# A change to a kernel

A Trainium2 kernel in Tile. Each change is traced through the code before it is run; then its result is given, and at the end why.

## The inputs

From the reference program:

~~~python
D_MODEL = 1024
BATCH = 1
SEQ = 512
DEPTH = 2
ATTN_WIDTH = D_MODEL // 2
HEAD_DIM = 64
N_ATTN_HEADS = ATTN_WIDTH // HEAD_DIM
CONV_WIDTH = D_MODEL - ATTN_WIDTH
CONV_K = 3
DILATED_BRANCHES = ((128, 1), (512, 4), (2048, 16))
BLOCK = 128
D_FF = 2816
N_SUB = 3
N_MOD = 3
IN_COLS = 3 * ATTN_WIDTH + 3 * CONV_WIDTH
EPS = 1e-6
NEG = -1e30
kernel_name = "hymba_dilated_attn_shortconv_macaron"
_drawn_inputs = setup_inputs
def setup_inputs(seed: int = 0) -> dict:
    key = jax.random.key(seed)
    ks = jax.random.split(key, 14)
    D = D_MODEL
    nrm = jax.random.normal
    return {
        "x": nrm(ks[0], (BATCH, SEQ, D), jnp.float32),
        "c": nrm(ks[1], (BATCH, D), jnp.float32),
        "w_ada": nrm(ks[2], (DEPTH, D, N_SUB * N_MOD * D), jnp.float32) * (0.5 * D ** -0.5),
        "b_ada": nrm(ks[3], (DEPTH, N_SUB * N_MOD * D), jnp.float32) * 0.02,
        "norm_g": 1.0 + 0.02 * nrm(ks[4], (DEPTH, N_SUB, D), jnp.float32),
        "w_in": nrm(ks[5], (DEPTH, D, IN_COLS), jnp.float32) * D ** -0.5,
        "q_norm_g": 1.0 + 0.02 * nrm(ks[6], (DEPTH, HEAD_DIM), jnp.float32),
        "k_norm_g": 1.0 + 0.02 * nrm(ks[7], (DEPTH, HEAD_DIM), jnp.float32),
        "conv_w": nrm(ks[8], (DEPTH, CONV_K, CONV_WIDTH), jnp.float32) * CONV_K ** -0.5,
        "conv_b": nrm(ks[9], (DEPTH, CONV_WIDTH), jnp.float32) * 0.02,
        "w_out": nrm(ks[10], (DEPTH, D, D), jnp.float32) * D ** -0.5,
        "ffn_w1": nrm(ks[11], (DEPTH, 2, D, 2 * D_FF), jnp.float32) * D ** -0.5,
        "ffn_w2": nrm(ks[12], (DEPTH, 2, D_FF, D), jnp.float32) * D_FF ** -0.5,
    }
def setup_inputs(seed=0):
    import zlib
    import numpy as np
    out = dict(_drawn_inputs(seed))
    spreads = {}
    factors = {'norm_g': 3.993, 'q_norm_g': 34.151, 'k_norm_g': 34.321, 'conv_b': 29.23}
    for name, (base, spread) in spreads.items():
        noise = np.random.default_rng([zlib.crc32(name.encode()), seed]).standard_normal(out[name].shape)
        drawn = base * np.exp(spread * noise) if base else spread * noise
        out[name] = __import__('jax').numpy.asarray(drawn.astype(out[name].dtype))
    for name, factor in factors.items():
        out[name] = (out[name] * factor).astype(out[name].dtype)
    return out
~~~

## The kernel

This version passes the check below. Parts that the changes do not touch are left out, as marked.

~~~python
import math
from contextlib import ExitStack, nullcontext
import numpy as np
import concourse.bass as bass
import concourse.tile as tile
from concourse import mybir
from concourse._compat import with_exitstack
F32 = mybir.dt.float32
F32R = mybir.dt.float32r
BF16 = mybir.dt.bfloat16
I32 = mybir.dt.int32
AF = mybir.ActivationFunctionType
ALU = mybir.AluOpType
AX = mybir.AxisListType
D = 1024
S = 512
DEPTH = 2
KD = D // 128
HEADS = 8
HD = 64
DFF = 2816
NF = DFF // 128
EPS = 1e-6
NEG = -1e30
NP = NF // 2
PARTS = ((0, 4), (4, 4), (8, 3))
MIXER = (("heads", 0), ("heads", 1), ("conv", 0), ("heads", 2), ("heads", 3), ("conv", 1), ("conv", 2), ("conv", 3))
SUMMED = 1536
ROOTED = 2560
DRAINED = 3328
PACE = 768
LATER = 2048
AHEAD = 2
LOADED = 2
MOVING = {2: 0, 1: 1, 3: 2, 5: 3, 7: 4, 6: 5, 4: 6}
SPLIT = 3
HALVES = (slice(0, 256), slice(256, 512))
def _units(t):
    for l in range(DEPTH):
        for s in range(3):
            if s == 1:
                for kind, n in MIXER:
                    if kind == "heads":
                        for u in range(4):
                            yield ("qkv", l, n, u), t["w_qkv"][l, n, u], 768
                    else:
                        for c in (2, 1, 0):
                            yield ("gcu", l, n, c), t["w_gcu"][l, n, c], D
                for j in range(KD):
                    yield ("out", l, j), t["w_out"][l, j], D
                continue
            which = s // 2
            for group in _ffn_order():
                for u in group:
                    if u[0] == "part":
                        p = u[1]
                        for j in range(KD):
                            src = t["w2a"][l, which, p, j] if p < 2 else t["w2b"][l, which, j]
                            yield ("w2", l, which, p, j), src, 2 * PARTS[p][1] * 128
                    else:
                        yield ("w1", l, which, *u), t["w1"][l, which, u[0]], D
def _ffn_order():
    order = [[(0, 1), (0, 2)], [(1, 1), (1, 2)], [(2, 1)], [(2, 2)]]
    order += [[u] for u in ((0, 5), (1, 5), (2, 5), (0, 6), (1, 6), (0, 7), (0, 4), (0, 3), (1, 7), (2, 6), (1, 4),
                            (1, 3))]
    ends = [p0 + n - 1 for p0, n in PARTS]
    for n in range(3, NP + 1):
        if n < NP:
            order += [[(n, p)] for p in (1, 2, 5)]
        order += [[(n - 1, 7)]]
        if n < NP:
            order += [[(n, 6)]]
        order += [[(n - 1, p)] for p in (4, 3)]
        if n - 1 in ends:
            order += [[("part", ends.index(n - 1))]]
    return order
@with_exitstack
def trunk(ctx: ExitStack, tc: tile.TileContext, t: dict):
    nc = tc.nc
    PSUM = bass.MemoryType.PSUM
    base = ctx.enter_context(tc.tile_pool(name="base", bufs=1))
    wp = ctx.enter_context(tc.tile_pool(name="wp", bufs=1))
    tmp = ctx.enter_context(tc.tile_pool(name="tmp", bufs=1))
    psum = ctx.enter_context(tc.tile_pool(name="psum", bufs=1, space=PSUM))
    def acc_bank():
        return psum.tile([128, 512], F32, name="acc", tag="acc", bufs=6)
    def tp_bank(dt=F32):
        return psum.tile([128, 512], dt, name="tp", tag="tp", bufs=2)
    s_bank = acc_bank
    def half_kb(name):
        return tmp.tile([128, S], F32, name=name, tag="ev", bufs=7)
    def sums():
        return tmp.tile([128, S], F32, name="ssq", tag="ssq", bufs=1)
    cb = base.tile([128, D], F32, name="cb")
    x = [base.tile([128, S], F32, name=f"x{j}") for j in range(KD)]
    par = base.tile([128, t["par"].shape[1]], F32, name="par")
    b_ada = par[:, 0:144].rearrange("p (l s m j) -> p l s m j", l=DEPTH, s=3, m=3)
# ... lines 98 to 100 left out
    ident = base.tile([128, 128], F32, name="ident")
    mask = base.tile([128, 512], F32, name="mask")
    identr = base.tile([128, 128], F32R, name="identr")
    ones = base.tile([128, 1], F32, name="ones")
    nc.vector.memset(ones, 1.0)
    row = base.tile([1, 128], F32, name="row")
    nc.vector.memset(row, 1.0)
    qkg = base.tile([128, DEPTH, 4, HD], F32, name="qkg")
    def late_constants():
        nc.sync.dma_start(mask, t["mask"])
        nc.sync.dma_start(qkg.rearrange("p l q h -> p (l q h)"), t["qkg"].to_broadcast([128, DEPTH * 4 * HD]))
        nc.vector.tensor_copy(identr, ident)
        for l in range(DEPTH):
            nc.vector.tensor_scalar(qkg[:, l, 0:2], qkg[:, l, 0:2], HD ** -0.5, None, op0=ALU.mult)
    def raw_tile():
        return wp.tile([128, 1024], F32, name="raw", tag="raw", bufs=6)
    def load(src, n=1024):
        raw = raw_tile()[:, :n]
        nc.sync.dma_start(raw, src)
        return raw
    def halves(key, raw, n=1024):
        pool, bufs = place.get(key, (wp, 4))
        hi = pool.tile([128, 1024], F32R, name="whi", tag="whi", bufs=bufs)[:, :n]
        lo = pool.tile([128, 1024], F32R, name="wlo", tag="wlo", bufs=bufs)[:, :n]
        nc.scalar.activation(hi, raw, AF.Copy)
        nc.vector.tensor_tensor(out=lo, in0=raw, in1=hi.bitcast(F32), op=ALU.subtract)
        return hi, lo
    order = list(_units(t))
    loaded, fetched = [], []
    blocks = {}
    sum_pool = []
    def negated(out, v):
        nc.scalar.activation(out, v, AF.Copy, scale=-1.0)
    def add_block(out, src):
        nc.gpsimd.dma_start(out, src, accum_op=ALU.add)
    def load_unit(key, src, n):
        if key[0] != "w1":
            return load(src, n)
        b11, b12, b21, b22 = (src[b] for b in range(4))
        pair, which = key[:4], key[4]
        if which == 1:
            a = sum_pool[0].tile([128, 1024], F32, name="sum", tag="sum", bufs=3)
            nc.sync.dma_start(a, b11)
            blocks[pair] = {"sum": a}
            return a
        if which in (2, 4):
            return load(b12 if which == 2 else b22)
        if which == 5:
            s = load(b21)
            add_block(s, b22)
            blocks[pair]["lower"] = s
            lower_added(pair)
            return s
        return None
    def lower_added(pair):
        b = blocks[pair]
        if "negated" in b and "lower" in b:
            add_block(b["sum"], b["lower"])
    def split_unit(key, raw, src, n):
        if key[0] != "w1":
            return halves(key, raw, n)
        pair, which = key[:4], key[4]
        b = blocks[pair]
        if which == 1:
            out = halves(key, raw)
            negated(raw, raw)
            b["negated"] = True
            lower_added(pair)
            return out
        if which == 6:
            a = b["sum"]
            out = halves(key, a)
            b["third"] = raw_tile()
            negated(b["third"], a)
            add_block(b["third"], src[3])
            negated(a, a)
            add_block(a, src[1])
            return out
        if which == 7:
            raw = b["third"]
        elif which == 3:
            raw = blocks.pop(pair)["sum"]
        return halves(key, raw)
    place = {}
    def fetch(upto):
        for i in range(len(loaded), min(upto + LOADED, len(order))):
            loaded.append(load_unit(*order[i]))
        for i in range(len(fetched), min(upto, len(order))):
            key, src, n = order[i]
            fetched.append(split_unit(key, loaded[i], src, n))
            loaded[i] = None
    used = [0]
    def weights(*key):
        i = used[0]
        used[0] += 1
        assert order[i][0] == key, (order[i][0], key)
        fetch(i + 1 + AHEAD)
        return fetched[i]
    steps = []
    def after(columns, step):
        steps.append([columns, step])
    def tick(columns):
        if steps:
            steps[0][0] -= columns
            while steps and steps[0][0] <= 0:
                over, step = steps.pop(0)
                step()
                if steps:
                    steps[0][0] += over
    def flush():
        while steps:
            steps.pop(0)[1]()
    def bulk(out, a, b, first, last):
        product(out, a, b, first, last)
        tick(out.shape[-1])
    def product(out, a, b, first, last):
        nc.tensor.matmul(out, a[0], b[0], start=first, stop=False)
        nc.tensor.matmul(out, a[0], b[1], start=False, stop=False)
        nc.tensor.matmul(out, a[1], b[0], start=False, stop=last)
    def shared_bulk(out, a, b, first):
        for i, (p, q) in enumerate(((a[0], b[0]), (a[0], b[1]), (a[1], b[0]))):
            nc.tensor.matmul(out, p, q, start=first and i == 0, stop=i == 2, skip_group_check=True)
        tick(out.shape[-1])
    mods = {}
    def mod_tile(l, s):
        raw = base.tile([128, 3, KD], F32, name=f"mod{l}{s}")
        fin = base.tile([128, 3, KD], F32, name=f"fin{l}{s}")
        mods[l, s] = raw, fin
        return raw, fin
    def ada_load(l, s, m, j):
        w = wp.tile([128, D], F32, name="ada", tag="ada", bufs=2)
        nc.sync.dma_start(w, t["w_ada"][l, (s * 3 + m) * KD + j])
        return w
    def ada_job(w, l, s, m, j):
        raw, _ = mods[l, s]
        nc.vector.scalar_tensor_tensor(w, w, 1.0, cb, op0=ALU.mult, op1=ALU.mult,
                                       accum_out=raw[:, m, j:j + 1])
    def ada_norm(l, s, j, raw=None):
        fin = mods[l, s][1]
        raw = mods[l, s][0][:, 0:2, j] if raw is None else raw
        nc.vector.tensor_tensor(out=fin[:, 0:2, j], in0=raw, in1=b_ada[:, l, s, 0:2, j], op=ALU.add)
        nc.vector.scalar_tensor_tensor(fin[:, 1, j], fin[:, 1, j], 1.0, norm_g[:, l, s, j],
                                       op0=ALU.add, op1=ALU.mult)
    def ada_gate(l, s):
        raw, fin = mods[l, s]
        nc.vector.tensor_tensor(out=fin[:, 2], in0=raw[:, 2], in1=b_ada[:, l, s, 2], op=ALU.add)
        if s != 1:
            nc.vector.tensor_scalar(fin[:, 2], fin[:, 2], 0.5, None, op0=ALU.mult)
    jobs = []
    ended = []
    ready = []
    def next_job(n=1):
        for _ in range(n):
            if jobs:
                fetch_job(2)
                f, args = jobs.pop(0)
                w = ready.pop(0)
                with tc.issue_after(ended[0].ins) if ended else nullcontext():
                    f(*w, *args)
    def fetch_job(n):
        for f, args in jobs[len(ready):n]:
            ready.append([ada_load(*args)] if f is ada_job else [])
    def later(l, s):
        def gate(l, s):
            for j in range(KD):
                jobs.append((ada_job, (l, s, 2, j)))
            jobs.append((ada_gate, (l, s)))
        def norm(l, s):
            mod_tile(l, s)
            for j in range(KD):
                for m in range(2):
                    jobs.append((ada_job, (l, s, m, j)))
            jobs.append((ada_norm, (l, s, slice(0, KD))))
# ... lines 274 to 283 left out
    def rsqrt(ss, n, inv):
        def small(dt=F32):
            return tmp.tile([128, 8], dt, name="sm", tag="sm", bufs=24)[:, :n]
        def product(p, q):
            o = small()
            nc.vector.tensor_tensor(out=o, in0=p, in1=q, op=ALU.mult)
            return o
        def line(p, k, c, dt=F32):
            o = small(dt)
            nc.vector.tensor_scalar(o, p, k, c, op0=ALU.mult, op1=ALU.add)
            return o
        def joined(p, c, q, op):
            o = small()
            nc.vector.scalar_tensor_tensor(o, p, c, q, op0=op, op1=ALU.mult)
            return o
        a = line(ss, inv, EPS)
        y = line(a.bitcast(I32), -0.5, float(0x5F1FFFF9), I32).bitcast(F32)
        k = 0.703952253
        y = joined(joined(product(y, y), -k, a, ALU.mult), k * 2.38924456, y, ALU.add)
        e = product(product(y, y), a)
        return joined(product(line(e, 0.375, -1.25), e), 1.875, y, ALU.add)
    def square(j, cols):
        sq = half_kb("sq")[:, :cols.stop - cols.start]
        nc.scalar.activation(sq, x[j][:, cols], AF.Square)
        return sq
    def squares(acc, j, cols):
        if j == 0:
            nc.scalar.activation(acc[:, cols], x[j][:, cols], AF.Square)
        else:
            nc.vector.tensor_tensor(out=acc[:, cols], in0=acc[:, cols], in1=square(j, cols), op=ALU.add)
    def inv_rms(parts, n):
        ss = tp_bank()
        for k, v in enumerate(parts):
            for i in range(n):
                nc.tensor.matmul(ss[:, i:i + 1], v[:, i * 128:(i + 1) * 128], ones, start=k == i == 0,
                                 stop=k == len(parts) - 1 and i == n - 1, skip_group_check=True)
        return rsqrt(ss[:, 0:n], n, 1.0 / D)
    def spread(r, rb=None):
        n = r.shape[-1]
        rb = tp_bank() if rb is None else rb
        for i in range(n):
            nc.tensor.transpose(rb[:, i * 128:(i + 1) * 128], r[:, i:i + 1].to_broadcast([128, 128]), ident)
        return rb[:, :n * 128]
    def new_h():
        two = [base.tile([128, 14 * S], F32R, name="h", tag="h", bufs=2) for _ in range(2)]
        return [two[k // 2][:, k % 2 * 7 * S:(k % 2 + 1) * 7 * S] for k in range(KD // 2)] + two
    def plain(h):
        hh = [h[k // 2][:, k % 2 * 1024:k % 2 * 1024 + 512] for k in range(KD)]
        hl = [h[k // 2][:, k % 2 * 1024 + 512:k % 2 * 1024 + 1024] for k in range(KD)]
        return hh, hl
    def moving(h, k, which):
        o = MOVING[which] * 512
        return h[k][:, o:o + 256], h[k][:, o + 256:o + 512]
    def scaled(z, l, s, rb, cols, j):
        nc.vector.scalar_tensor_tensor(z, x[j][:, cols], mods[l, s][1][:, 1, j:j + 1], rb, op0=ALU.mult, op1=ALU.mult)
    def shifted(hi, lo, l, s, z, j):
        shift = mods[l, s][1][:, 0, j:j + 1]
        nc.scalar.activation(hi, z, AF.Identity, bias=shift)
        nc.vector.scalar_tensor_tensor(lo, z, shift, hi.bitcast(F32), op0=ALU.add, op1=ALU.subtract)
    def modulate(h, l, s, rb, cols, j):
        hh, hl = plain(h)
        z = half_kb("z")[:, :cols.stop - cols.start]
        scaled(z, l, s, rb, cols, j)
        shifted(hh[j][:, cols], hl[j][:, cols], l, s, z, j)
    class Blocks:
        def __init__(self, l, s, h, pool, first):
            self.l, self.s, self.h, self.pool = l, s, h, pool
            self.first = [v.rearrange("p (k i n) -> p k i n", k=2, i=2) for v in first]
            self.late = {}
            self.made = set()
        def shift(self, out, z, j):
            nc.scalar.activation(out, z, AF.Identity, bias=mods[self.l, self.s][1][:, 0, j:j + 1])
        def early(self, rb, k):
            z = half_kb("z").rearrange("p (i n) -> p i n", i=2)
            v = self.first[k // 2][:, k % 2]
            for i, j in enumerate((2 * k + 1, 2 * k)):
                scaled(z[:, i], self.l, self.s, rb, HALVES[0], j)
                self.shift(v[:, i], z[:, i], j)
            to = self.h[k][:, 0:1024].rearrange("p (c i n) -> p c i n", c=2, i=2)
            split(to[:, :, 0], to[:, :, 1], v)
        def put(self, two, which, v):
            o = MOVING[which] * 512
            to = self.h[KD // 2 + two].rearrange("p (k c) -> p k c", k=2)[:, :, o:o + 512]
            split(to[:, :, 0:256], to[:, :, 256:512], v)
        def combine(self, out, a, b):
            nc.vector.tensor_tensor(out=out, in0=a, in1=b, op=ALU.subtract)
        def t1(self, rb, two):
            b12, b22 = [self.pool.tile([128, S], F32, name="tv", tag="tv", bufs=4)
                        .rearrange("p (k n) -> p k n", k=2) for _ in range(2)]
            t = half_kb("t").rearrange("p (k n) -> p k n", k=2)
            for i, v in enumerate((b12, b22)):
                for k in range(2):
                    j = 4 * two + 2 * k + i
                    scaled(v[:, k], self.l, self.s, rb, HALVES[1], j)
                    self.shift(v[:, k], v[:, k], j)
                if i == 0:
                    self.combine(t, b12, self.first[two][:, :, 1])
            self.put(two, 5, t)
            self.late[two] = b12, b22, t
            self.made.add((5, two))
        def t2(self, two):
            b12, b22, t = self.late[two]
            self.combine(t, b22, t)
            self.put(two, 6, t)
            self.made.add((6, two))
        def t3(self, two):
            b12, b22, t = self.late[two]
            self.combine(b12, b22, b12)
            self.put(two, 7, b12)
            self.made.add((7, two))
        def t4(self, two):
            b12, b22, t = self.late[two]
            self.combine(t, self.first[two][:, :, 0], t)
            self.put(two, 4, t)
            self.put(two, 3, b22)
            self.made.add((4, two))
            self.made.add((3, two))
    def split(hi, lo, v):
        nc.scalar.activation(hi, v, AF.Copy)
        return nc.vector.tensor_tensor(out=lo, in0=v, in1=hi.bitcast(F32), op=ALU.subtract)
    class Tail:
        blocks = []
        def __init__(self, l, s):
            self.l, self.s = l, s
            self.nl, self.ns = (l, s + 1) if s < 2 else (l + 1, 0)
            self.last = self.nl == DEPTH
            if not self.last:
                self.acc = sums()
                self.parts = {}
        def add(self, j, ps, cols, done):
            gate = mods[self.l, self.s][1][:, 2, j:j + 1]
            nc.vector.scalar_tensor_tensor(x[j][:, cols], ps, gate, x[j][:, cols], op0=ALU.mult, op1=ALU.add)
            if done and self.last:
                nc.sync.dma_start(t["out"][j][:, cols], x[j][:, cols])
            elif done and j < KD - SPLIT:
                squares(self.acc, j, cols)
            elif done:
                self.parts.setdefault(cols.start, [self.acc[:, cols]]).append(square(j, cols))
        def run(self, ks, key, done, pool=None, side_by_side=0):
            ws = {}
            n = len(ks)
            def products(ps, j, cols, which):
                for i in which:
                    a = [w[:, i * 128:(i + 1) * 128] for w in ws[j]]
                    bulk(ps, a, [v[:, cols] for v in ks[i]], i == 0, i == n - 1)
            def part(j, cols):
                ps = acc_bank()[:, :cols.stop - cols.start]
                products(ps, j, cols, range(n))
                self.add(j, ps, cols, done)
            full = KD - SPLIT if done else KD
            j0 = 0
            if side_by_side:
                banks = [acc_bank() for _ in range(2)]
                for j in range(2):
                    ws[j] = weights(*key, j)
                    products(banks[j], j, slice(0, S), range(n - side_by_side))
                for j in range(2):
                    products(banks[j], j, slice(0, S), range(n - side_by_side, n))
                    self.add(j, banks[j], slice(0, S), done)
                next_job(4)
                j0 = 2
            for j in range(j0, full):
                ws[j] = weights(*key, j)
                part(j, slice(0, S))
                next_job(2)
            if full == KD:
                return None
            for j in range(full, KD):
                ws[j] = weights(*key, j)
            fetch(used[0] + 4 - SPLIT)
            h = blocks = None
            if not self.last:
                h = new_h()
                blocks = Blocks(self.nl, self.ns, h, *pool()) if self.ns != 1 else None
            def norm(cols):
                r = []
                after(SUMMED, lambda: r.append(inv_rms(self.parts[cols.start], 2)))
                after(ROOTED, lambda: r.append(spread(r[0])))
                return r
            def change(half, rb):
                for j in range(KD):
                    modulate(h, self.nl, self.ns, rb, HALVES[half], j)
            r = None
            for cols in HALVES:
                for j in range(full, KD):
                    part(j, cols)
# ... lines 470 to 489 left out
    def evacuation(l, which, hid_pool):
        banks, sums_of = {}, {}
        hid = {}
        def silu(v):
            nc.scalar.activation(v, v, AF.Silu)
        def added(n, i, bank):
            v = sums_of[n, i]
            nc.vector.tensor_tensor(out=v, in0=bank, in1=v, op=ALU.add)
            return v
        def copied(n, i):
            sums_of[n, i] = half_kb("ev")
            nc.scalar.activation(sums_of[n, i], banks[n, "a"], AF.Copy)
        def hidden(n, half, gate, up):
            if n not in hid:
                hp = hid_pool[0]
                hid[n] = [hp.tile([128, 2, S], F32R, name=m, tag=m, bufs=PARTS[0][1]) for m in ("hidh", "hidl")]
            v = half_kb("hid")
            nc.vector.tensor_tensor(out=v, in0=up, in1=gate, op=ALU.mult)
            a, b = [z[:, :, HALVES[half]] for z in hid[n]]
            ended[:] = [split(a, b, v.rearrange("p (f n) -> p f n", f=2))]
        def done(n, p):
            if p == 1:
                copied(n, 1)
            elif p == 2:
                silu(added(n, 1, banks.pop((n, "b"))))
            elif p == 6:
                copied(n, 2)
            elif p == 7:
                copied(n, 3)
                added(n, 3, banks[n, "c"])
            elif p == 4:
                hidden(n, 0, sums_of.pop((n, 1)), banks.pop((n, "a")))
            elif p == 3:
                gate = added(n, 2, banks.pop((n, "c")))
                silu(gate)
                hidden(n, 1, gate, sums_of.pop((n, 3)))
                sums_of.pop((n, 2))
        return banks, done, hid
    BANKS = {1: "a", 6: "a", 7: "a", 4: "a", 2: "b", 5: "c", 3: "c"}
    class Feed:
        def __init__(self, l, which, h, group, banks):
            self.h, self.group, self.banks = h, group, banks
            self.opened = set()
            self.ws = []
            for n, p in group:
                self.ws.append(weights("w1", l, which, n, p))
                if p in (1, 2, 5):
                    banks[n, BANKS[p]] = acc_bank()
                    self.opened.add((n, p))
        def step(self, k):
            for (n, p), w in zip(self.group, self.ws):
                while p > 2 and (p, k // 2) not in Tail.blocks[0].made:
                    steps.pop(0)[1]()
                for f in range(2):
                    o = (f * 4 + k) * 128
                    shared_bulk(self.banks[n, BANKS[p]][:, f * 256:f * 256 + 256], [v[:, o:o + 128] for v in w],
                                moving(self.h, k, p), (n, p) in self.opened and k == f == 0)
    def feed(l, which, h, group, banks, done):
        f = Feed(l, which, h, group, banks)
        for k in range(KD // 2):
            f.step(k)
        for n, p in group:
            done(n, p)
    def ffn(l, s, h, carried, groups=()):
        which = s // 2
# ... lines 555 to 557 left out
        banks, done, hid = evacuation(l, which, pool)
        todo = _ffn_order()
        if groups:
            todo = todo[groups[1]:]
            groups[0](banks, done)
        while todo[0][0] != (0, 4):
            feed(l, which, h, todo.pop(0), banks, done)
        flush()
        carried.close()
        stack = ExitStack()
        pool.append(stack.enter_context(tc.tile_pool(name="hid", bufs=1)))
        for group in todo:
            if group[0][0] != "part":
                feed(l, which, h, group, banks, done)
                if s == l == 0 and group[0][0] < PARTS[0][1]:
                    next_job(group[0][1] in (7, 4, 3))
                else:
                    next_job(group[0][1] == 3)
                continue
            p = group[0][1]
            p0, np = PARTS[p]
            ks = [[z[:, f] for z in hid[n]] for n in range(p0, p0 + np) for f in range(2)]
            def room():
                hp = pool[0]
                return (stack.enter_context(tc.tile_pool(name="next", bufs=1)),
                        [hp.tile([128, D], F32, name="hva", tag=m, bufs=PARTS[0][1]) for m in ("hidh", "hidl")])
            out = tail.run(ks, ("w2", l, which, p), p == len(PARTS) - 1, room, 2 if p == len(PARTS) - 1 else 0)
        next_job(len(jobs))
        return out, stack
    def mixer(l, s, h):
        hh, hl = plain(h)
        spare = [z[:, 4 * S:] for z in h[:KD // 2]]
        turns = {"v": 0, "abb": 0}
        def spare_part(name, n):
            i = turns[name]
            turns[name] = (i + 1) % (12 if name == "v" else 6)
            per = 3 * S // n
            return spare[i // per + (0 if name == "v" else 2)][:, i % per * n:i % per * n + n]
        tail = Tail(l, s)
        with tc.tile_pool(name="mix", bufs=1) as mp:
            y = {}
            def project(g):
                ws = [weights("qkv", l, g, u) for u in range(4)]
                qk, v = [], []
                for pair in ((0, 1), (2, 3)):
# ... lines 603 to 611 left out
                    ss = tmp.tile([128, 8], F32, name="sm", tag="sm", bufs=24)
                    raw = []
                    for i, ps in enumerate(banks):
                        sq = mp.tile([128, 256], F32, name="qq", tag="qq", bufs=2)
# ... lines 616 to 620 left out
                        qn = mp.tile([128, 256], F32, name="qn", tag="qn", bufs=3).rearrange("p (a h) -> p a h", h=HD)
# ... lines 622 to 625 left out
                    for i, qn in enumerate(raw):
                        nc.vector.tensor_tensor(out=qn, in0=qn, op=ALU.mult,
                                                in1=r[:, 4 * i:4 * i + 4, None].to_broadcast([128, 4, HD]))
                        qt = mp.tile([128, 6, 2, HD], F32R, name="qk", tag="qk", bufs=4)
# ... lines 630 to 633 left out
            def attend(g, qk, v):
                y[g] = mp.tile([128, S], F32, name="ya", tag="y", bufs=8)
                stacks = [[None] * 3 for _ in range(2)]
                probs, moved = {}, {}
                def lift(i, n):
                    stacks[i][n] = stack(qk, i + 2 * n)
                def soften(b, i):
                    probs[b, i] = softmax(b, stacks[i])
                def turn(b, i):
                    half = b // 2
                    if b % 2 == 0:
                        moved[half, i] = [mp.tile([128, 4, 256], F32R, name=n, tag=n, bufs=2) for n in ("ph", "pl")]
# ... lines 646 to 653 left out
                def weigh(half, i):
                    ps = s_bank()[:, :256]
                    n = 2 * half + 2
                    for c in range(n):
                        for m, z in enumerate(moved[half, i]):
                            nc.tensor.matmul(ps, v[c][:, i], z[:, c], start=c == m == 0, stop=c == n - 1 and m == 1)
                    rows, others = slice(64 * i, 64 * i + 64), slice(64 - 64 * i, 128 - 64 * i)
                    out = y[g][rows, HALVES[half]]
                    nc.scalar.activation(out, ps[others], AF.Copy)
                    nc.vector.tensor_tensor(out=out, in0=ps[rows], in1=out, op=ALU.add)
# ... lines 664 to 671 left out
            def stack(qk, c):
                ps = tp_bank(F32R)
                for b in range(4):
                    nc.tensor.transpose(ps[:, b * 128:(b + 1) * 128], qk[b][:, c], identr)
                st = spare_part("abb", S)
                nc.scalar.activation(st, ps.bitcast(F32), AF.Copy)
                return st
            def softmax(b, stacks):
# ... lines 680 to 686 left out
                m = tmp.tile([128, 8], F32, name="sm", tag="sm", bufs=24)
# ... lines 688 to 693 left out
            def conv(j):
# ... lines 695 to 702 left out
                cu = mp.tile([128, S + 2], F32, name="cu", tag="cu", bufs=1)
# ... lines 704 to 706 left out
                yt = mp.tile([128, S], F32, name="yc", tag="y", bufs=8)
# ... lines 708 to 726 left out
        op = stack.enter_context(tc.tile_pool(name="out", bufs=1))
# ... lines 728 to 730 left out
    def first_tiles(pool):
        return [pool.tile([128, D], F32, name="hva", tag="hva", bufs=2) for _ in range(2)]
    def open_sums():
        sum_stack.append(ExitStack())
        sum_pool[:] = [sum_stack[0].enter_context(tc.tile_pool(name="sum", bufs=1))]
# ... lines 736 to 739 left out
    sp = stack.enter_context(tc.tile_pool(name="start", bufs=1))
    ada = []
    def load_ada():
        ada.append(sp.tile([128, 2, KD, 128], F32, name="ada", tag="ada", bufs=3))
        nc.sync.dma_start(ada[-1].rearrange("p i k n -> p (i k n)"), t["w_ada0"][len(ada) - 1])
    c = [half_kb("c")[0:1] for _ in range(2)]
    for half in range(2):
        nc.sync.dma_start(c[half], t["c"][:, half * 512:half * 512 + 512])
    cs = sp.tile([128, KD], F32, name="cs")
    nc.sync.dma_start(cs, t["cT"])
    for j in range(KD):
        nc.sync.dma_start(x[j], t["xT"][j])
        if j == 3:
            nc.sync.dma_start(ident, t["ident"])
            nc.sync.dma_start(par, t["par"])
    load_ada()
    load_ada()
    fetch(2)
    load_ada()
    nc.scalar.activation(cs, cs, AF.Silu)
    for half in range(2):
        ps = acc_bank()
        cols = slice(half * 512, half * 512 + 512)
        nc.tensor.matmul(ps, row, c[half], start=True, stop=True)
        nc.scalar.activation(cb[:, cols], ps, AF.Silu)
    rb = spread(inv_rms([square(j, slice(0, S)) for j in range(KD)], 4), acc_bank())
    h = new_h()
    first = Blocks(0, 0, h, sp, first_tiles(sp))
    Tail.blocks[:] = [first]
    mod_banks = {}
    def ada_products(k, m):
        if m == 0:
            mod_banks[k] = tp_bank()
        for i in range(2):
            for kt in range(KD):
                nc.tensor.matmul(mod_banks[k][:, 2 * m + i:2 * m + i + 1], ada[2 * k + m][:, i, kt], cs[:, kt:kt + 1],
                                 start=m == i == kt == 0, stop=kt == KD - 1, skip_group_check=True)
        if 2 * k + m + 3 < KD:
            load_ada()
    def side_by_side(banks, done):
        groups = _ffn_order()[:2]
        f = None
        ada_products(0, 0)
        for k in range(KD // 2):
            ada_products(k, 1)
            ada_norm(0, 0, slice(2 * k, 2 * k + 2), mod_banks.pop(k)[:, 0:4].rearrange("p (m i) -> p m i", m=2))
            first.early(rb[:, 0:256], k)
            if k == 0:
                f = Feed(0, 0, h, groups[0] + groups[1], banks)
            if k + 1 < KD // 2:
                ada_products(k + 1, 0)
            f.step(k)
            if k % 2:
                first.t1(rb[:, 256:512], k // 2)
        for n, p in groups[0] + groups[1]:
            done(n, p)
        late_constants()
        for step in (first.t2, first.t3, first.t4):
            for two in range(2):
                after(LATER // 2, lambda step=step, two=two: step(two))
    groups = (side_by_side, 2)
    for l in range(DEPTH):
        for s in range(3):
# ... lines 803 to 811 left out
def _mask():
    p = np.arange(128)[:, None]
    s = np.arange(512)[None, :]
    dist = 384 + p - s
    n = np.zeros((128, 512), np.int64)
    for window, dilation in ((128, 1), (512, 4), (2048, 16)):
        n += (dist >= 0) & (dist <= window) & (dist % dilation == 0)
    return np.where(n > 0, np.log(np.maximum(n, 1)), NEG).astype(np.float32)
def _laid_out(inp):
    c = np.ascontiguousarray
    a = {k: np.asarray(v) for k, v in inp.items()}
    out = {}
    out["c"] = c(a["c"].reshape(1, D))
    out["xT"] = c(a["x"][0].T.reshape(KD, 128, S))
    out["w_ada"] = c(a["w_ada"].transpose(0, 2, 1).reshape(DEPTH, 72, 128, D))
    out["cT"] = c(a["c"].reshape(KD, 128).T)
    w = a["w_ada"][0][:, :2 * D].reshape(KD, 128, 2, KD // 2, 2, 128)
    out["w_ada0"] = c(w.transpose(3, 2, 1, 4, 0, 5).reshape(KD, 128, 2 * D))
    out["par"] = c(np.concatenate([
        a["b_ada"].reshape(DEPTH * 72, 128).T,
        a["norm_g"].reshape(DEPTH * 3 * KD, 128).T,
        a["conv_w"].reshape(DEPTH, 3, 4, 128).transpose(3, 0, 2, 1).reshape(128, 24),
        a["conv_b"].reshape(DEPTH * 4, 128).T], axis=1))
    out["ident"] = np.eye(128, dtype=np.float32)
    out["mask"] = _mask()
    q, k = a["q_norm_g"], a["k_norm_g"]
    out["qkg"] = c(np.stack([q, q, k, k], axis=1).reshape(1, DEPTH * 4 * HD))
    w = a["w_in"]
    qkv = w[:, :, :1536].reshape(DEPTH, 4, 2, 128, 3, 4, 128)
    out["w_qkv"] = c(qkv.transpose(0, 5, 1, 3, 2, 4, 6).reshape(DEPTH, 4, 4, 128, 768))
    gcu = w[:, :, 1536:].reshape(DEPTH, KD, 128, 3, 4, 128)
    out["w_gcu"] = c(gcu.transpose(0, 4, 3, 2, 1, 5).reshape(DEPTH, 4, 3, 128, D))
    wo = a["w_out"].reshape(DEPTH, KD, 128, KD, 128)
    wo = np.concatenate([wo[:, 4:], wo[:, :4]], axis=1)
    out["w_out"] = c(wo.transpose(0, 3, 2, 1, 4).reshape(DEPTH, KD, 128, D))
    w1 = a["ffn_w1"].reshape(DEPTH, 2, KD // 2, 2, 128, 2, NP, 2, 128)
    out["w1"] = c(w1.transpose(0, 1, 6, 5, 3, 4, 7, 2, 8).reshape(DEPTH, 2, NP, 4, 128, D))
    w2 = a["ffn_w2"].reshape(DEPTH, 2, NF, 128, KD, 128)
    wa = w2[:, :, :16].reshape(DEPTH, 2, 2, 8, 128, KD, 128)
    out["w2a"] = c(wa.transpose(0, 1, 2, 5, 4, 3, 6).reshape(DEPTH, 2, 2, KD, 128, D))
    out["w2b"] = c(w2[:, :, 16:].transpose(0, 1, 4, 3, 2, 5).reshape(DEPTH, 2, KD, 128, 768))
    return out
def kernel(**inputs):
    import concourse.bacc as bacc
    from concourse.bass_utils import run_bass_kernel_spmd as run
    nc = bacc.Bacc("TRN2", target_bir_lowering=False, num_devices=1, dynamic_dma_scratch_size=4096)
    arrays, aps = {}, {}
    for name, a in _laid_out(inputs).items():
        arrays[f"in_{name}"] = a
        aps[name] = nc.dram_tensor(f"in_{name}", a.shape, F32, kind="ExternalInput").ap()
    aps["out"] = nc.dram_tensor("out_0", (KD, 128, S), F32, kind="ExternalOutput").ap()
    with tile.TileContext(nc) as tc:
        trunk(tc, aps)
    r = run(nc, [arrays], core_ids=[0])
    out = r.results[0]["out_0"]
    return np.ascontiguousarray(out.reshape(D, S).T)[None]
~~~

## The check

Each version is built for the chip and then run in the instruction-level simulator with its race detector on. The run must end, and the outputs must be finite and agree with the reference within bounds. A version can fail by a data race, a semaphore race, a deadlock, NaN or inf, wrong values, a read of memory that it has not written, or a refusal by the build. The simulator fills memory that was never written with NaN and refuses most reads of bytes that still belong to an earlier tile. Tile gives a tile its slot at its first write; tiles of one tag take their slots in the order in which the code first writes them, while other ready work may be reordered; a deadlock over slots is found when the kernel is built. The race detector takes semaphore waits and drains, with what follows from them, as order. Queue order serves between TensorE's matmuls and transposes, except in the row-tile case below; on another engine it does not order a compute instruction's write after an earlier compute instruction's read, whatever the distance. It also counts as data races, when nothing orders them, two engines on one PSUM bank and 32-partition quadrant, reads included; two matmuls from different row tiles of one tiling mode into one bank and quadrant; and two Pool instructions in which different Q7 cores both read or both write the same 16 partitions, the cores being counted from each operand's start partition. A wait on an engine's compute instruction covers its earlier compute instructions. Most reads of SBUF or PSUM bytes last written under another tensor's name are refused, padding included.

## Change 1, to the kernel above

~~~diff
--- before.py
+++ after.py
@@ -32,6 +32,7 @@
 LATER = 2048
 AHEAD = 2
 LOADED = 2
+SUMS = 2
 MOVING = {2: 0, 1: 1, 3: 2, 5: 3, 7: 4, 6: 5, 4: 6}
 SPLIT = 3
 HALVES = (slice(0, 256), slice(256, 512))
@@ -61,19 +62,19 @@
                         yield ("w1", l, which, *u), t["w1"][l, which, u[0]], D
 def _ffn_order():
     order = [[(0, 1), (0, 2)], [(1, 1), (1, 2)], [(2, 1)], [(2, 2)]]
-    order += [[u] for u in ((0, 5), (1, 5), (2, 5), (0, 6), (1, 6), (0, 7), (0, 4), (0, 3), (1, 7), (2, 6), (1, 4),
-                            (1, 3))]
+    order += [[u] for u in ((0, 5), (1, 5), (0, 6), (1, 6), (0, 7), (1, 7), (0, 4), (0, 3), (2, 5), (1, 4), (1, 3),
+                            (2, 6), (3, 1), (2, 7), (3, 2), (2, 4), (2, 3))]
     ends = [p0 + n - 1 for p0, n in PARTS]
-    for n in range(3, NP + 1):
-        if n < NP:
-            order += [[(n, p)] for p in (1, 2, 5)]
-        order += [[(n - 1, 7)]]
-        if n < NP:
-            order += [[(n, 6)]]
-        order += [[(n - 1, p)] for p in (4, 3)]
+    for n in range(3, NP):
+        order += [[(n, 5)], [(n, 6)]]
         if n - 1 in ends:
             order += [[("part", ends.index(n - 1))]]
-    return order
+        for p, q in ((1, 7), (2, 4)):
+            if n + 1 < NP:
+                order += [[(n + 1, p)]]
+            order += [[(n, q)]]
+        order += [[(n, 3)]]
+    return order + [[("part", len(PARTS) - 1)]]
 @with_exitstack
 def trunk(ctx: ExitStack, tc: tile.TileContext, t: dict):
     nc = tc.nc
@@ -113,7 +114,7 @@
         for l in range(DEPTH):
             nc.vector.tensor_scalar(qkg[:, l, 0:2], qkg[:, l, 0:2], HD ** -0.5, None, op0=ALU.mult)
     def raw_tile():
-        return wp.tile([128, 1024], F32, name="raw", tag="raw", bufs=6)
+        return wp.tile([128, 1024], F32, name="raw", tag="raw", bufs=5)
     def load(src, n=1024):
         raw = raw_tile()[:, :n]
         nc.sync.dma_start(raw, src)
@@ -126,11 +127,9 @@
         nc.vector.tensor_tensor(out=lo, in0=raw, in1=hi.bitcast(F32), op=ALU.subtract)
         return hi, lo
     order = list(_units(t))
-    loaded, fetched = [], []
+    loaded, fetched = {}, []
     blocks = {}
     sum_pool = []
-    def negated(out, v):
-        nc.scalar.activation(out, v, AF.Copy, scale=-1.0)
     def add_block(out, src):
         nc.gpsimd.dma_start(out, src, accum_op=ALU.add)
     def load_unit(key, src, n):
@@ -138,53 +137,47 @@
             return load(src, n)
         b11, b12, b21, b22 = (src[b] for b in range(4))
         pair, which = key[:4], key[4]
+        b = blocks.setdefault(pair, {})
         if which == 1:
-            a = sum_pool[0].tile([128, 1024], F32, name="sum", tag="sum", bufs=3)
-            nc.sync.dma_start(a, b11)
-            blocks[pair] = {"sum": a}
-            return a
-        if which in (2, 4):
-            return load(b12 if which == 2 else b22)
+            b[11] = sum_pool[0].tile([128, 1024], F32, name="left", tag="left", bufs=3)
+            nc.sync.dma_start(b[11], b11)
+            return b[11]
         if which == 5:
-            s = load(b21)
-            add_block(s, b22)
-            blocks[pair]["lower"] = s
-            lower_added(pair)
-            return s
-        return None
-    def lower_added(pair):
-        b = blocks[pair]
-        if "negated" in b and "lower" in b:
-            add_block(b["sum"], b["lower"])
+            b["sum"] = sum_pool[0].tile([128, 1024], F32, name="sum", tag="sum", bufs=2)
+            nc.sync.dma_start(b["sum"], b21)
+            add_block(b["sum"], b22)
+            return b["sum"]
+        if which == 2:
+            b[12] = load(b12)
+            return b[12]
+        return load(b22) if which == 4 else None
     def split_unit(key, raw, src, n):
         if key[0] != "w1":
             return halves(key, raw, n)
         pair, which = key[:4], key[4]
         b = blocks[pair]
+        if which == 6:
+            raw = b.pop("sum")
+        elif which == 7:
+            raw = b.pop(11)
+        elif which == 3:
+            raw = blocks.pop(pair)[12]
+        out = halves(key, raw)
         if which == 1:
-            out = halves(key, raw)
-            negated(raw, raw)
-            b["negated"] = True
-            lower_added(pair)
-            return out
-        if which == 6:
-            a = b["sum"]
-            out = halves(key, a)
-            b["third"] = raw_tile()
-            negated(b["third"], a)
-            add_block(b["third"], src[3])
-            negated(a, a)
-            add_block(a, src[1])
-            return out
-        if which == 7:
-            raw = b["third"]
-        elif which == 3:
-            raw = blocks.pop(pair)["sum"]
-        return halves(key, raw)
+            nc.scalar.activation(raw, raw, AF.Copy, scale=-1.0)
+        elif which == 5:
+            nc.vector.tensor_tensor(out=raw, in0=raw, in1=b[11], op=ALU.add)
+            add_block(b[11], src[2])
+        elif which == 6:
+            nc.vector.tensor_tensor(out=b[12], in0=b[12], in1=raw, op=ALU.subtract)
+        return out
     place = {}
+    lead = [AHEAD, LOADED, SUMS]
     def fetch(upto):
-        for i in range(len(loaded), min(upto + LOADED, len(order))):
-            loaded.append(load_unit(*order[i]))
+        for i in range(min(upto + lead[1] + lead[2], len(order))):
+            key, src, n = order[i]
+            if i not in loaded and (i < upto + lead[1] or key[0] == "w1" and key[4] == 5):
+                loaded[i] = load_unit(key, src, n)
         for i in range(len(fetched), min(upto, len(order))):
             key, src, n = order[i]
             fetched.append(split_unit(key, loaded[i], src, n))
@@ -194,7 +187,7 @@
         i = used[0]
         used[0] += 1
         assert order[i][0] == key, (order[i][0], key)
-        fetch(i + 1 + AHEAD)
+        fetch(i + 1 + lead[0])
         return fetched[i]
     steps = []
     def after(columns, step):
@@ -235,10 +228,9 @@
         raw, _ = mods[l, s]
         nc.vector.scalar_tensor_tensor(w, w, 1.0, cb, op0=ALU.mult, op1=ALU.mult,
                                        accum_out=raw[:, m, j:j + 1])
-    def ada_norm(l, s, j, raw=None):
-        fin = mods[l, s][1]
-        raw = mods[l, s][0][:, 0:2, j] if raw is None else raw
-        nc.vector.tensor_tensor(out=fin[:, 0:2, j], in0=raw, in1=b_ada[:, l, s, 0:2, j], op=ALU.add)
+    def ada_norm(l, s, j):
+        raw, fin = mods[l, s]
+        nc.vector.tensor_tensor(out=fin[:, 0:2, j], in0=raw[:, 0:2, j], in1=b_ada[:, l, s, 0:2, j], op=ALU.add)
         nc.vector.scalar_tensor_tensor(fin[:, 1, j], fin[:, 1, j], 1.0, norm_g[:, l, s, j],
                                        op0=ALU.add, op1=ALU.mult)
     def ada_gate(l, s):
@@ -302,21 +294,18 @@
         y = joined(joined(product(y, y), -k, a, ALU.mult), k * 2.38924456, y, ALU.add)
         e = product(product(y, y), a)
         return joined(product(line(e, 0.375, -1.25), e), 1.875, y, ALU.add)
-    def square(j, cols):
-        sq = half_kb("sq")[:, :cols.stop - cols.start]
-        nc.scalar.activation(sq, x[j][:, cols], AF.Square)
-        return sq
     def squares(acc, j, cols):
         if j == 0:
             nc.scalar.activation(acc[:, cols], x[j][:, cols], AF.Square)
-        else:
-            nc.vector.tensor_tensor(out=acc[:, cols], in0=acc[:, cols], in1=square(j, cols), op=ALU.add)
-    def inv_rms(parts, n):
+            return
+        sq = half_kb("sq")[:, :cols.stop - cols.start]
+        nc.scalar.activation(sq, x[j][:, cols], AF.Square)
+        nc.vector.tensor_tensor(out=acc[:, cols], in0=acc[:, cols], in1=sq, op=ALU.add)
+    def inv_rms(acc, n):
         ss = tp_bank()
-        for k, v in enumerate(parts):
-            for i in range(n):
-                nc.tensor.matmul(ss[:, i:i + 1], v[:, i * 128:(i + 1) * 128], ones, start=k == i == 0,
-                                 stop=k == len(parts) - 1 and i == n - 1, skip_group_check=True)
+        for i in range(n):
+            nc.tensor.matmul(ss[:, i:i + 1], acc[:, i * 128:(i + 1) * 128], ones, start=(i == 0), stop=(i == n - 1),
+                             skip_group_check=True)
         return rsqrt(ss[:, 0:n], n, 1.0 / D)
     def spread(r, rb=None):
         n = r.shape[-1]
@@ -388,7 +377,7 @@
             self.made.add((6, two))
         def t3(self, two):
             b12, b22, t = self.late[two]
-            self.combine(b12, b22, b12)
+            self.combine(b12, b12, b22)
             self.put(two, 7, b12)
             self.made.add((7, two))
         def t4(self, two):
@@ -409,16 +398,13 @@
             self.last = self.nl == DEPTH
             if not self.last:
                 self.acc = sums()
-                self.parts = {}
         def add(self, j, ps, cols, done):
             gate = mods[self.l, self.s][1][:, 2, j:j + 1]
             nc.vector.scalar_tensor_tensor(x[j][:, cols], ps, gate, x[j][:, cols], op0=ALU.mult, op1=ALU.add)
             if done and self.last:
                 nc.sync.dma_start(t["out"][j][:, cols], x[j][:, cols])
-            elif done and j < KD - SPLIT:
+            elif done:
                 squares(self.acc, j, cols)
-            elif done:
-                self.parts.setdefault(cols.start, [self.acc[:, cols]]).append(square(j, cols))
         def run(self, ks, key, done, pool=None, side_by_side=0):
             ws = {}
             n = len(ks)
@@ -440,12 +426,12 @@
                 for j in range(2):
                     products(banks[j], j, slice(0, S), range(n - side_by_side, n))
                     self.add(j, banks[j], slice(0, S), done)
-                next_job(4)
                 j0 = 2
             for j in range(j0, full):
                 ws[j] = weights(*key, j)
                 part(j, slice(0, S))
-                next_job(2)
+                if not done:
+                    next_job(2)
             if full == KD:
                 return None
             for j in range(full, KD):
@@ -457,7 +443,7 @@
                 blocks = Blocks(self.nl, self.ns, h, *pool()) if self.ns != 1 else None
             def norm(cols):
                 r = []
-                after(SUMMED, lambda: r.append(inv_rms(self.parts[cols.start], 2)))
+                after(SUMMED, lambda: r.append(inv_rms(self.acc[:, cols], 2)))
                 after(ROOTED, lambda: r.append(spread(r[0])))
                 return r
             def change(half, rb):
@@ -566,13 +552,13 @@
         carried.close()
         stack = ExitStack()
         pool.append(stack.enter_context(tc.tile_pool(name="hid", bufs=1)))
-        for group in todo:
+        for at, group in enumerate(todo):
             if group[0][0] != "part":
                 feed(l, which, h, group, banks, done)
-                if s == l == 0 and group[0][0] < PARTS[0][1]:
-                    next_job(group[0][1] in (7, 4, 3))
-                else:
-                    next_job(group[0][1] == 3)
+                if group[0][1] in (7, 3):
+                    left = len(jobs) - 2 * KD * sum(g[0][0] == "part" and g[0][1] < len(PARTS) - 1 for g in todo[at:])
+                    places = sum(g[0][1] in (7, 3) for g in todo[at:])
+                    next_job(max(0, -(-left // places)))
                 continue
             p = group[0][1]
             p0, np = PARTS[p]
@@ -582,7 +568,7 @@
                 return (stack.enter_context(tc.tile_pool(name="next", bufs=1)),
                         [hp.tile([128, D], F32, name="hva", tag=m, bufs=PARTS[0][1]) for m in ("hidh", "hidl")])
             out = tail.run(ks, ("w2", l, which, p), p == len(PARTS) - 1, room, 2 if p == len(PARTS) - 1 else 0)
-        next_job(len(jobs))
+        assert not jobs, len(jobs)
         return out, stack
     def mixer(l, s, h):
         hh, hl = plain(h)
@@ -740,13 +726,11 @@
     sp = stack.enter_context(tc.tile_pool(name="start", bufs=1))
     ada = []
     def load_ada():
-        ada.append(sp.tile([128, 2, KD, 128], F32, name="ada", tag="ada", bufs=3))
-        nc.sync.dma_start(ada[-1].rearrange("p i k n -> p (i k n)"), t["w_ada0"][len(ada) - 1])
+        ada.append(sp.tile([128, 2, D], F32, name="ada", tag="ada", bufs=3))
+        nc.sync.dma_start(ada[-1], t["w_ada"][0, 0:2 * KD].rearrange("(m j) p n -> j p m n", m=2)[len(ada) - 1])
     c = [half_kb("c")[0:1] for _ in range(2)]
     for half in range(2):
         nc.sync.dma_start(c[half], t["c"][:, half * 512:half * 512 + 512])
-    cs = sp.tile([128, KD], F32, name="cs")
-    nc.sync.dma_start(cs, t["cT"])
     for j in range(KD):
         nc.sync.dma_start(x[j], t["xT"][j])
         if j == 3:
@@ -754,43 +738,41 @@
             nc.sync.dma_start(par, t["par"])
     load_ada()
     load_ada()
+    lead[:] = 0, 0, 0
     fetch(2)
-    load_ada()
-    nc.scalar.activation(cs, cs, AF.Silu)
     for half in range(2):
         ps = acc_bank()
         cols = slice(half * 512, half * 512 + 512)
         nc.tensor.matmul(ps, row, c[half], start=True, stop=True)
         nc.scalar.activation(cb[:, cols], ps, AF.Silu)
-    rb = spread(inv_rms([square(j, slice(0, S)) for j in range(KD)], 4), acc_bank())
+    acc = sums()
+    for j in range(KD):
+        squares(acc, j, slice(0, S))
+    load_ada()
+    rb = spread(inv_rms(acc, 4), acc_bank())
     h = new_h()
     first = Blocks(0, 0, h, sp, first_tiles(sp))
     Tail.blocks[:] = [first]
-    mod_banks = {}
-    def ada_products(k, m):
-        if m == 0:
-            mod_banks[k] = tp_bank()
-        for i in range(2):
-            for kt in range(KD):
-                nc.tensor.matmul(mod_banks[k][:, 2 * m + i:2 * m + i + 1], ada[2 * k + m][:, i, kt], cs[:, kt:kt + 1],
-                                 start=m == i == kt == 0, stop=kt == KD - 1, skip_group_check=True)
-        if 2 * k + m + 3 < KD:
-            load_ada()
     def side_by_side(banks, done):
         groups = _ffn_order()[:2]
-        f = None
-        ada_products(0, 0)
+        feeds = []
         for k in range(KD // 2):
-            ada_products(k, 1)
-            ada_norm(0, 0, slice(2 * k, 2 * k + 2), mod_banks.pop(k)[:, 0:4].rearrange("p (m i) -> p m i", m=2))
+            for j in (2 * k, 2 * k + 1):
+                for m in range(2):
+                    ada_job(ada[j][:, m], 0, 0, m, j)
+                if len(ada) < KD:
+                    load_ada()
+            ada_norm(0, 0, slice(2 * k, 2 * k + 2))
             first.early(rb[:, 0:256], k)
-            if k == 0:
-                f = Feed(0, 0, h, groups[0] + groups[1], banks)
-            if k + 1 < KD // 2:
-                ada_products(k + 1, 0)
-            f.step(k)
-            if k % 2:
-                first.t1(rb[:, 256:512], k // 2)
+            if k < 2:
+                feeds.append(Feed(0, 0, h, groups[k], banks))
+            for f in feeds:
+                for i in range(k) if f is feeds[-1] and k == 1 else ():
+                    f.step(i)
+                f.step(k)
+            if k > 1:
+                first.t1(rb[:, 256:512], k - 2)
+        lead[:] = AHEAD, LOADED, SUMS
         for n, p in groups[0] + groups[1]:
             done(n, p)
         late_constants()
@@ -824,9 +806,6 @@
     out["c"] = c(a["c"].reshape(1, D))
     out["xT"] = c(a["x"][0].T.reshape(KD, 128, S))
     out["w_ada"] = c(a["w_ada"].transpose(0, 2, 1).reshape(DEPTH, 72, 128, D))
-    out["cT"] = c(a["c"].reshape(KD, 128).T)
-    w = a["w_ada"][0][:, :2 * D].reshape(KD, 128, 2, KD // 2, 2, 128)
-    out["w_ada0"] = c(w.transpose(3, 2, 1, 4, 0, 5).reshape(KD, 128, 2 * D))
     out["par"] = c(np.concatenate([
         a["b_ada"].reshape(DEPTH * 72, 128).T,
         a["norm_g"].reshape(DEPTH * 3 * KD, 128).T,
@@ -854,7 +833,7 @@
 def kernel(**inputs):
     import concourse.bacc as bacc
     from concourse.bass_utils import run_bass_kernel_spmd as run
-    nc = bacc.Bacc("TRN2", target_bir_lowering=False, num_devices=1, dynamic_dma_scratch_size=4096)
+    nc = bacc.Bacc("TRN2", target_bir_lowering=False, num_devices=1, dynamic_dma_scratch_size=2048)
     arrays, aps = {}, {}
     for name, a in _laid_out(inputs).items():
         arrays[f"in_{name}"] = a
~~~

### Trace

**Step 1. The diff in order.**
- `_ffn_order`: new visiting order; the last part comes after the loop.
- `raw` goes from 6 to 5 buffers. `loaded` becomes a dict. New tags are `left` (3) and `sum` (2), in place of `sum` (3).
- `load_unit` and `split_unit`: weight combinations are formed differently. `lead` holds the prefetch distances, and unit 5 loads earlier.
- `ada_norm` drops its `raw` argument; `squares` and `inv_rms`: sums of squares go through one `acc`.
- `t3`: sign flipped.
- `Tail` and `ffn`: job pacing changes, and a final `assert not jobs` is added.
- Start: modulation through `ada_job` on VectorE; two feeds instead of one.
- DMA scratch goes from 4096 to 2048. `half_kb`, tag `ev` with `bufs=7`, is not touched.

**Step 2. Does the weight algebra still match the moving operands?** The `w1` layout gives `src[0..3]` = W11, W12, W21, W22.
- Unit 1 leaves `b[11] = -W11`.
- Unit 5 multiplies by W21+W22. It then turns `sum` into W21+W22-W11 and accumulates W21 into `b[11]`, giving W21-W11.
- Unit 6 uses `sum`, then sets `b[12] = W12 - sum`, which unit 3 uses.
- Unit 7 uses W21-W11, and the new `t3` gives X12-X22. The earlier pair was W11-W21 with X22-X12, so the two signs cancel and the product is unchanged.

Unit 4 is W22 with the unchanged `t4`. The values hold.

**Step 3. Does the order respect data needs?** Within n=0 it is 1,2,5,6,7,4,3, and the same for n=1 and n=2.
- A middle trip, n=4, gives (4,5),(4,6),part 0,(5,1),(4,7),(5,2),(4,4),(4,3). Part 0 needs hidden 0..3, and (3,3) came in the previous trip.
- The last trip, n=10, gives 5,6,7,4,3, and then part 2 follows.

Bank "a" accumulates 1,6,7,4 and bank "c" accumulates 5,3, as `done` expects.

**Step 4. PSUM `acc`, six banks.** At the start rb, 0a, 0b, 1a and 1b are live, which is five. Later 0a, 1a, 2a, 0c and 1c are live, again five. (0,4) and (0,3) free 0a and 0c before (2,5) opens 2c. In the loop the live set is na, nc, (n+1)a and (n+1)b. The banks fit.

**Step 5. SBUF space.** `left` plus `sum` is 5 × 4096 = 20480 bytes against 12288, and `raw` falls by 4096, so the net growth is 4096. The scratch setting falls by 2048.

| Item | Bytes |
|---|---|
| cb, x | 20480 |
| par, ident, mask, identr, ones, row, qkg | about 6560 |
| mods | about 1152 |
| h | 57344 |
| raw | 20480 |
| whi, wlo | 32768 |
| ada | 8192 |
| ev, ssq, sm | 17152 |
| left, sum | 20480 |
| hid | 32768 |
| next (`tv`) | 8192 |

The sum is about 225568 bytes. The active partition is 229376, and 2048 less leaves 227328, so it fits by about 1.7 KiB if the scratch costs its nominal size per partition. The start stage has ada 24576 + hva 8192 + `tv` 8192 = 40960, the same as hid plus next. The `mix` and `out` pools are not totalled here, so no refusal is established.

**Step 6. Tag `ev` under the new order: how many tiles live at once?** Each `copied(n, i)` takes a `half_kb("ev")` and stores it in `sums_of`. `hidden` takes another:
`v = half_kb("hid")`, first written by
`nc.vector.tensor_tensor(out=v, in0=up, in1=gate, op=ALU.mult)`.
Both use tag `ev` with seven slots. The last readers are:
- `(n,1)`: `hidden` at p=4.
- `(n,2)`: its last uses are `added`, then `silu` and `hidden` at p=3.
- `(n,3)`: `hidden` at p=3.

The walk for layer 0, sublayer 0:

| Group | New `ev` tile | Live |
|---|---|---|
| (0,1),(1,1) | two | 2 |
| (2,1) | (2,1) | 3 |
| (0,5),(1,5) | none | 3 |
| (0,6) | (0,2) | 4 |
| (1,6) | (1,2) | 5 |
| (0,7) | (0,3) | 6 |
| (1,7) | (1,3) | 7 |
| (0,4) | `hid` v | 8 wanted |

**Step 7. Are the `t` tiles of `t1` also counted?** Two more `ev` tiles live until `t4`. Six steps of 1024 columns are queued, and each group ticks 4 × 2 × 256 = 2048, so all six are done after (2,1),(2,2),(0,5). They are gone by (0,6), and the count of step 6 stands without them.

**Step 8. Can any of the seven be released before `v` is written?**
- Tile (0,1) is `gate` of that very multiply, so its release waits for the write of `v`.
- Tiles (0,2) and (0,3) end with the `hidden` of (0,3). Its own `v` is a later tile of the same tag, and first writes keep code order.
- Tiles (1,1) and (2,1) end in `hidden` at (1,4) and (2,4), and (1,2) and (1,3) end at (1,3), all behind this `v`.

No slot can come free, and reordering ready work does not help. The wait closes on itself.

**Step 9. Does this way of counting also condemn the order before?** There, after (0,7), the live tiles are (0,1),(1,1),(2,1),(0,2),(1,2),(0,3), six in all, and (0,4) takes the seventh for `v`. Then `v` and (0,1) go. (0,3) peaks at six and drops to three, and only then does (1,7) add its tile. The peak was exactly seven, matching `bufs=7`. Moving (1,7) ahead of (0,4) adds the eighth.

**Step 10. Weight buffers, briefly.** Tag `left` holds the units for n=0,1,2 until their unit 7. (3,1) comes after (0,7) and (1,7), so three slots serve it. Tag `sum` holds 0 and 1 until their unit 6, and (2,5) follows both. `raw` holds `b[12]` for 0,1,2 until unit 3, leaving two for unit 4 and the fourth W12, and (3,2) comes after (0,3) and (1,3). No earlier blockage is seen.

**Step 11. Accumulating DMA ordering.** `add_block(b[11], src[2])` follows a VectorE read and a ScalarE write of the same tile. Tile tracks both and adds the waits. The Trainium skill, in "DMA: Bandwidth & Descriptors", requires waiting for the earlier DMA's semaphore before an accumulate on the same bytes. The tile dependencies between the load of `sum` and its `add_block` supply that wait.

**Step 12. Job count.** `later` is partly left out, so `assert not jobs` cannot be settled. It concerns tracing alone, and no printed line shows it failing.

**Step 13. Weighing.** The `ev` shortage is certain on every schedule: eight live tiles against seven slots at (0,4) in the first FFN. The space margin and the job assertion are only possible faults. The forecast is a slot deadlock found when the kernel is built.

Verdict before the run: it deadlocks (chance of passing: 4 in 100).

### Result

The version deadlocked.

~~~text
DeadlockException: Deadlock detected!
Tile ada_785 (needed by I-786, InstDMACopy from kernel.py::225) is waiting for a slot of tag 'ada' (without tag= or offset=, a tile's tag is its name) of pool 'wp' (bufs=2); all of that tag's slots are held by ada_780, ada_782.
Tile hid_742 (needed by I-743, InstTensorTensor from kernel.py::493) is waiting for a slot of tag 'ev' of pool 'tmp' (bufs=7); all of that tag's slots are held by ev_397, ev_401, ev_466, ev_610, ev_640, ev_670, ev_703.
Tile sum_1685 (needed by I-1686, InstDMACopy from kernel.py::147) is waiting for a slot of tag 'sum' (without tag= or offset=, a tile's tag is its name) of pool 'sum' (bufs=2); all of that tag's slots are held by sum_1142, sum_899.
Tile left_1823 (needed by I-1824, InstDMACopy from kernel.py::143) is waiting for a slot of tag 'left' (without tag= or offset=, a tile's tag is its name) of pool 'sum' (bufs=3); all of that tag's slots are held by left_1031, left_1571, left_788.
Tile raw_1356 (needed by I-1357, InstDMACopy from kernel.py::120) is waiting for a slot of tag 'raw' (without tag= or offset=, a tile's tag is its name) of pool 'wp' (bufs=5); all of that tag's slots are held by raw_1108, raw_1140, raw_1275, raw_1313, raw_854.
Tile acc_1115 (needed by I-1116, InstMatmult from kernel.py::215) is waiting for a slot of tag 'acc' (without tag= or offset=, a tile's tag is its name) of pool 'psum' (bufs=6); all of that tag's slots are held by acc_1004, acc_211, acc_249, acc_435, acc_794, acc_936.
Tile whi_1069 (needed by I-1071, InstActivation from kernel.py::126) is waiting for a slot of tag 'whi' (without tag= or offset=, a tile's tag is its name) of pool 'wp' (bufs=4); all of that tag's slots are held by whi_1000, whi_1033, whi_902, whi_963.
If the tiles on a line above must be live at the same time, raise bufs= for their tag or give some of them another tag.
  line 842, in kernel: with tile.TileContext(nc) as tc:
~~~

## Trying a fix

Step 6 found it: hid_742, written at line 493, wants an eighth slot of tag 'ev' (bufs=7), because (1, 6) and (1, 7) precede (0, 4). A repair must delay evacuations of n=1; an eighth buffer costs 2048 bytes where step 5 leaves about 1.7 KiB.

~~~diff
--- before.py
+++ after.py
@@ -63,5 +63,5 @@
 def _ffn_order():
     order = [[(0, 1), (0, 2)], [(1, 1), (1, 2)], [(2, 1)], [(2, 2)]]
-    order += [[u] for u in ((0, 5), (1, 5), (0, 6), (1, 6), (0, 7), (1, 7), (0, 4), (0, 3), (2, 5), (1, 4), (1, 3),
+    order += [[u] for u in ((0, 5), (1, 5), (0, 6), (0, 7), (0, 4), (0, 3), (1, 6), (1, 7), (2, 5), (1, 4), (1, 3),
                             (2, 6), (3, 1), (2, 7), (3, 2), (2, 4), (2, 3))]
     ends = [p0 + n - 1 for p0, n in PARTS]
~~~

At (0, 7) five sums are live; `t4` precedes (0, 4), where `v` makes six. After (0, 3) two sums remain, and later peaks are five. Unit (2, 5) loads after sum 0 is finished, so two `sum` slots serve; `left`, `raw` and the six banks also fit in code order. Remaining risks are the total space, `assert not jobs`, and whether enough jobs run before part 0, which rest partly on left-out lines. Chance of passing: 77 in 100.

The patched version passed the check.

The run confirms that the reordered units pass, the space and `assert not jobs` included; the patched version was not run on a chip. It cures the shortage. It gives up `(1, 6)` between `(0, 6)` and `(0, 7)`, so `(0, 7)` directly awaits the copy from bank "a". "A repair must delay evacuations of n=1" is too strong: one evacuation is enough, since delaying `(1, 7)` alone leaves six tiles before `(0, 4)`, and `v` takes the seventh slot. The job count rested on left-out lines.

## Why change 1 failed

By the check's stated rule, tiles of one tag take their slots in the code's order of first writes, so a slot must come free through work that does not itself need a later tile of that tag. Before the change `(1, 7)` stood behind `(0, 4)` and `(0, 3)`, whose `hidden` calls had by then released the tiles of n=0, and that placing kept the peak at seven.

On a chip. The build stops while the instructions are being ordered, so no program exists and nothing reaches a chip.

The trace in hindsight. The forecast was right. Step 6 decided it by its count at `(0, 4)`, step 8 closed the exits, and step 9 showed why the older order passed.

Step 5 left the space total open. The patched version has the same pools and sizes and passed, so it fits. Step 12 rested on the partly omitted `later`. The failing build reached the end of `with tile.TileContext(nc) as tc:`, so its tracing had finished and `assert not jobs` held; the patched version passed it too, with `(1, 7)` as one more place for jobs. The pass also settles step 11 as far as the check goes. It bears out step 10 only for the patched order, in which `(1, 6)` and `(1, 7)` stand behind `(0, 3)`.

To carry over. When a change reorders units whose results sit in tiles of one shared tag, count the live tiles of that tag after every unit, and include the temporary that the consuming step must write before it can release any of them.
